# Placement of the two fold matmuls relative to the value products in the tensor engine's expert loop

A Trainium2 kernel in raw Bass, reviewed for correctness before it was run.

## The reference

~~~python
import math
import jax, jax.numpy as jnp
from jax import lax
import numpy as np
D_MODEL = 1024
BATCH = 1
SEQ = 512
DEPTH = 1
DEC_BATCH = 8
DEC_SEQ = 4
PAST_LEN = 4096
PAGE_SIZE = 128
DN_HEADS = 8
DN_HEAD_DIM = 128
DN_WIDTH = DN_HEADS * DN_HEAD_DIM
QKV_WIDTH = 3 * DN_WIDTH
CONV_WIDTH = 4
DN_CHUNK = 64
POOL_WINDOWS = (2, 4, 8, 16)
POOL_GROUPS = len(POOL_WINDOWS)
POOL_GROUP_DIM = 128
POOL_WIDTH = POOL_GROUPS * POOL_GROUP_DIM
POOL_OUT_GROUP = D_MODEL // POOL_GROUPS
POOL_BUF = max(POOL_WINDOWS) - 1
IN_WIDTH = QKV_WIDTH + 2 * DN_HEADS + DN_WIDTH + POOL_WIDTH + 2 * D_MODEL
PEER_HEADS = 8
PEER_NKEYS = 128
PEER_EXPERTS = PEER_NKEYS * PEER_NKEYS
PEER_TOPK = 16
PEER_KEY_HALF = 128
PEER_TOKEN_BLOCK = 512
EPS = 1e-6
kernel_name = 'hybrid_deltanet_pool_peer_adaln_step'
def rmsnorm(x, g):
    xf = x.astype(jnp.float32)
    y = xf * lax.rsqrt(jnp.mean(xf * xf, axis=-1, keepdims=True) + EPS)
    return (y * g.astype(jnp.float32)).astype(x.dtype)
def l2norm(x):
    return x * lax.rsqrt(jnp.sum(x * x, axis=-1, keepdims=True) + EPS)
def short_conv(x, buf, w):
    L = x.shape[1]
    xp = jnp.concatenate([buf.astype(x.dtype), x], axis=1)
    y = sum(xp[:, k:k + L] * w[k] for k in range(CONV_WIDTH))
    return jax.nn.silu(y), xp[:, L:]
def gated_delta_rule(q, k, v, g, beta, s0):
    f32 = jnp.float32
    B, L, H, Dk = q.shape
    Dv = v.shape[-1]
    C = L if L <= DN_CHUNK else math.gcd(L, DN_CHUNK)
    N = L // C
    def to_chunks(t):
        t = jnp.moveaxis(t.astype(f32), 2, 1)
        return t.reshape((B, H, N, C) + t.shape[3:])
    q, k, v, g, beta = [to_chunks(t) for t in (q, k, v, g, beta)]
    q = q * (Dk ** -0.5)
    g = jnp.cumsum(g, axis=-1)
    k_beta = k * beta[..., None]
    v_beta = v * beta[..., None]
    idx = jnp.arange(C)
    causal = idx[:, None] >= idx[None, :]
    strict = idx[:, None] > idx[None, :]
    decay = jnp.exp(jnp.where(causal, g[..., :, None] - g[..., None, :], -jnp.inf))
    lower = jnp.einsum('bhnid,bhnjd->bhnij', k_beta, k) * decay * strict
    a_mat = lower + jnp.eye(C, dtype=f32)
    rhs = jnp.concatenate([v_beta, k_beta * jnp.exp(g)[..., None]], axis=-1)
    sol = lax.linalg.triangular_solve(a_mat, rhs, left_side=True, lower=True, unit_diagonal=True)
    u, w = sol[..., :Dv], sol[..., Dv:]
    qk = jnp.einsum('bhnid,bhnjd->bhnij', q, k) * decay
    g_last = g[..., -1]
    k_tail = k * jnp.exp(g_last[..., None] - g)[..., None]
    xs = tuple(jnp.moveaxis(t, 2, 0) for t in (q, qk, u, w, g, g_last, k_tail))
    def step(S, inp):
        q_c, qk_c, u_c, w_c, g_c, gl_c, kt_c = inp
        v_new = u_c - jnp.einsum('bhck,bhkv->bhcv', w_c, S)
        o = (jnp.einsum('bhck,bhkv->bhcv', q_c * jnp.exp(g_c)[..., None], S)
             + jnp.einsum('bhij,bhjv->bhiv', qk_c, v_new))
        S = S * jnp.exp(gl_c)[..., None, None] + jnp.einsum('bhck,bhcv->bhkv', kt_c, v_new)
        return S, o
    S, o = lax.scan(step, s0.astype(f32), xs)
    o = jnp.moveaxis(o, 0, 2).reshape(B, H, L, Dv)
    return jnp.moveaxis(o, 1, 2), S
def deltanet_branch(qkv_raw, b_raw, a_raw, z, conv_buf, s0, conv_w, a_log, dt_bias, dn_norm_g):
    f32 = jnp.float32
    B, L, _ = qkv_raw.shape
    qkv, new_conv = short_conv(qkv_raw, conv_buf, conv_w)
    qkv = qkv.astype(f32).reshape(B, L, 3, DN_HEADS, DN_HEAD_DIM)
    q = l2norm(qkv[:, :, 0])
    k = l2norm(qkv[:, :, 1])
    v = qkv[:, :, 2]
    beta = jax.nn.sigmoid(b_raw.astype(f32))
    g = -jnp.exp(a_log.astype(f32)) * jax.nn.softplus(a_raw.astype(f32) + dt_bias.astype(f32))
    o, s_new = gated_delta_rule(q, k, v, g, beta, s0)
    zf = z.astype(f32).reshape(B, L, DN_HEADS, DN_HEAD_DIM)
    o = (o * lax.rsqrt(jnp.mean(o * o, axis=-1, keepdims=True) + EPS)
         * dn_norm_g.astype(f32) * jax.nn.silu(zf))
    return o.reshape(B, L, DN_WIDTH).astype(qkv_raw.dtype), new_conv, s_new.astype(s0.dtype)
def pool_branch(p_in, buf, start, w_pool, pool_scale):
    f32 = jnp.float32
    B, L, _ = p_in.shape
    xf = p_in.astype(f32)
    seq = jnp.concatenate([buf.astype(f32), xf], axis=1)
    cs = jnp.concatenate([jnp.zeros((B, 1, POOL_WIDTH), f32), jnp.cumsum(seq, axis=1)], axis=1)
    top = cs[:, POOL_BUF + 1:POOL_BUF + 1 + L]
    pos = start + jnp.arange(L)
    means = []
    for gi, win in enumerate(POOL_WINDOWS):
        lo, hi = gi * POOL_GROUP_DIM, (gi + 1) * POOL_GROUP_DIM
        s = top[..., lo:hi] - cs[:, POOL_BUF + 1 - win:POOL_BUF + 1 - win + L, lo:hi]
        cnt = jnp.minimum(pos + 1, win).astype(f32)
        means.append(s / cnt[None, :, None])
    pooled = (jnp.concatenate(means, axis=-1) - xf).reshape(B, L, POOL_GROUPS, POOL_GROUP_DIM)
    y = jnp.einsum('blgc,gco->blgo', pooled, w_pool.astype(f32)).reshape(B, L, D_MODEL)
    y = y * pool_scale.astype(f32)
    return y.astype(p_in.dtype), seq[:, -POOL_BUF:].astype(buf.dtype)
def peer(h, w_query, sub_keys, expert_u, expert_v):
    f32 = jnp.float32
    B, L, D = h.shape
    T = B * L
    x = h.reshape(T, D)
    q = (x @ w_query).astype(f32).reshape(T, PEER_HEADS, 2, PEER_KEY_HALF)
    scores = jnp.einsum('thpd,hpnd->thpn', q, sub_keys.astype(f32))
    s_top, i_top = lax.top_k(scores, PEER_TOPK)
    cand = s_top[:, :, 0, :, None] + s_top[:, :, 1, None, :]
    cand_idx = i_top[:, :, 0, :, None] * PEER_NKEYS + i_top[:, :, 1, None, :]
    best, sel = lax.top_k(cand.reshape(T, PEER_HEADS, PEER_TOPK * PEER_TOPK), PEER_TOPK)
    idx = jnp.take_along_axis(cand_idx.reshape(T, PEER_HEADS, PEER_TOPK * PEER_TOPK), sel, axis=-1)
    gates = jax.nn.softmax(best, axis=-1)
    HK = PEER_HEADS * PEER_TOPK
    nb = T if T <= PEER_TOKEN_BLOCK else math.gcd(T, PEER_TOKEN_BLOCK)
    def token_block(args):
        xb, ib, gb = args
        act = jax.nn.gelu(jnp.einsum('td,tkd->tk', xb, expert_u[ib]).astype(f32), approximate=False)
        coef = (gb * act).astype(xb.dtype)
        return jnp.einsum('tk,tkd->td', coef, expert_v[ib])
    out = lax.map(token_block, (x.reshape(T // nb, nb, D),
                                idx.reshape(T // nb, nb, HK),
                                gates.reshape(T // nb, nb, HK)))
    return out.reshape(B, L, D).astype(h.dtype)
def trunk_layer(x, c, conv_buf, s0, pool_buf, start,
                w_ada, b_ada, norm1_g, w_in, conv_w, a_log, dt_bias, dn_norm_g,
                w_pool, pool_scale, w_out, norm2_g, w_query, sub_keys, expert_u, expert_v):
    B = x.shape[0]
    mod = (jax.nn.silu(c) @ w_ada + b_ada).reshape(B, 6, D_MODEL)[:, :, None, :]
    sh1, sc1, g1, sh2, sc2, g2 = [mod[:, i] for i in range(6)]
    h = rmsnorm(x, norm1_g) * (1 + sc1) + sh1
    proj = h @ w_in
    widths = (QKV_WIDTH, DN_HEADS, DN_HEADS, DN_WIDTH, POOL_WIDTH, D_MODEL, D_MODEL)
    offs = [int(o) for o in np.cumsum(widths)[:-1]]
    qkv_raw, b_raw, a_raw, z, pool_in, gate_a, gate_b = jnp.split(proj, offs, axis=-1)
    o_dn, new_conv, new_s = deltanet_branch(qkv_raw, b_raw, a_raw, z, conv_buf, s0,
                                            conv_w, a_log, dt_bias, dn_norm_g)
    o_pool, new_pool = pool_branch(pool_in, pool_buf, start, w_pool, pool_scale)
    mixed = jax.nn.sigmoid(gate_a) * o_dn + jax.nn.sigmoid(gate_b) * o_pool
    x = x + g1 * (mixed @ w_out)
    h2 = rmsnorm(x, norm2_g) * (1 + sc2) + sh2
    x = x + g2 * peer(h2, w_query, sub_keys, expert_u, expert_v)
    return x, new_conv, new_s, new_pool
def setup_inputs(seed: int = 0) -> dict:
    key = jax.random.key(seed)
    ks = jax.random.split(key, 24)
    f32 = jnp.float32
    D = D_MODEL
    def nrm(k, shape, s):
        return jax.random.normal(k, shape, f32) * s
    return {
        'x_prompt': nrm(ks[0], (BATCH, SEQ, D), 1.0),
        'x_sample': nrm(ks[1], (DEC_BATCH, DEC_SEQ, D), 1.0),
        'c_prompt': nrm(ks[2], (BATCH, D), 1.0),
        'c_sample': nrm(ks[3], (DEC_BATCH, D), 1.0),
        'state_conv': nrm(ks[4], (DEPTH, DEC_BATCH, CONV_WIDTH - 1, QKV_WIDTH), 1.0),
        'state_delta': nrm(ks[5], (DEPTH, DEC_BATCH, DN_HEADS, DN_HEAD_DIM, DN_HEAD_DIM), 0.05),
        'state_pool': nrm(ks[6], (DEPTH, DEC_BATCH, POOL_BUF, POOL_WIDTH), 1.0),
        'w_ada': nrm(ks[7], (DEPTH, D, 6 * D), 0.5 * D ** -0.5),
        'b_ada': nrm(ks[8], (DEPTH, 6 * D), 0.02),
        'norm1_g': 1.0 + nrm(ks[9], (DEPTH, D), 0.02),
        'w_in': nrm(ks[10], (DEPTH, D, IN_WIDTH), D ** -0.5),
        'conv_w': nrm(ks[11], (DEPTH, CONV_WIDTH, QKV_WIDTH), CONV_WIDTH ** -0.5),
        'a_log': jnp.log(jax.random.uniform(ks[12], (DEPTH, DN_HEADS), f32, 1.0, 8.0)),
        'dt_bias': nrm(ks[13], (DEPTH, DN_HEADS), 0.1),
        'dn_norm_g': 1.0 + nrm(ks[14], (DEPTH, DN_HEAD_DIM), 0.02),
        'w_pool': nrm(ks[15], (DEPTH, POOL_GROUPS, POOL_GROUP_DIM, POOL_OUT_GROUP), POOL_GROUP_DIM ** -0.5),
        'pool_scale': 1.0 + nrm(ks[16], (DEPTH, D), 0.1),
        'w_out': nrm(ks[17], (DEPTH, D, D), D ** -0.5),
        'norm2_g': 1.0 + nrm(ks[18], (DEPTH, D), 0.02),
        'w_query': nrm(ks[19], (DEPTH, D, PEER_HEADS * 2 * PEER_KEY_HALF), D ** -0.5),
        'sub_keys': nrm(ks[20], (DEPTH, PEER_HEADS, 2, PEER_NKEYS, PEER_KEY_HALF), PEER_KEY_HALF ** -0.5),
        'expert_u': nrm(ks[21], (DEPTH, PEER_EXPERTS, D), D ** -0.5),
        'expert_v': nrm(ks[22], (DEPTH, PEER_EXPERTS, D), 0.5),
        'final_norm_g': 1.0 + nrm(ks[23], (D,), 0.02),
    }
def reference(x_prompt, x_sample, c_prompt, c_sample, state_conv, state_delta, state_pool,
              w_ada, b_ada, norm1_g, w_in, conv_w, a_log, dt_bias, dn_norm_g,
              w_pool, pool_scale, w_out, norm2_g, w_query, sub_keys, expert_u, expert_v,
              final_norm_g):
    bp = x_prompt.shape[0]
    dt = x_prompt.dtype
    zero_conv = jnp.zeros((bp, CONV_WIDTH - 1, QKV_WIDTH), dt)
    zero_delta = jnp.zeros((bp, DN_HEADS, DN_HEAD_DIM, DN_HEAD_DIM), state_delta.dtype)
    zero_pool = jnp.zeros((bp, POOL_BUF, POOL_WIDTH), dt)
    yp, ys = x_prompt, x_sample
    conv_p, delta_p, pool_p, conv_s, delta_s, pool_s = [], [], [], [], [], []
    for layer in range(DEPTH):
        wl = (w_ada[layer], b_ada[layer], norm1_g[layer], w_in[layer], conv_w[layer],
              a_log[layer], dt_bias[layer], dn_norm_g[layer], w_pool[layer], pool_scale[layer],
              w_out[layer], norm2_g[layer], w_query[layer], sub_keys[layer],
              expert_u[layer], expert_v[layer])
        yp, cp, sp, pp = trunk_layer(yp, c_prompt, zero_conv, zero_delta, zero_pool, 0, *wl)
        ys, cs, ss, ps = trunk_layer(ys, c_sample, state_conv[layer], state_delta[layer],
                                     state_pool[layer], PAST_LEN, *wl)
        conv_p.append(cp)
        delta_p.append(sp)
        pool_p.append(pp)
        conv_s.append(cs)
        delta_s.append(ss)
        pool_s.append(ps)
    y_prompt = rmsnorm(yp, final_norm_g)
    y_sample = rmsnorm(ys, final_norm_g)
    return (y_prompt, y_sample,
            jnp.stack(conv_p), jnp.stack(delta_p), jnp.stack(pool_p),
            jnp.stack(conv_s), jnp.stack(delta_s), jnp.stack(pool_s))
_drawn_inputs = setup_inputs
def setup_inputs(seed=0):
    import zlib
    import numpy as np
    out = dict(_drawn_inputs(seed))
    spreads = {}
    factors = {'state_delta': 3.396,
     'dt_bias': 3.33,
     'dn_norm_g': 8.0,
     'pool_scale': 2.94,
     'norm2_g': 4.54,
     'final_norm_g': 2.91}
    for name, (base, spread) in spreads.items():
        noise = np.random.default_rng([zlib.crc32(name.encode()), seed]).standard_normal(out[name].shape)
        drawn = base * np.exp(spread * noise) if base else spread * noise
        out[name] = __import__('jax').numpy.asarray(drawn.astype(out[name].dtype))
    for name, factor in factors.items():
        out[name] = (out[name] * factor).astype(out[name].dtype)
    return out
~~~

## The kernel before

This version passed the check below.

Parts that the change does not touch are left out, as marked.

~~~python
from contextlib import ExitStack
import numpy as np
import concourse.bass as bass
from concourse import mybir
F32 = mybir.dt.float32
F32R = mybir.dt.float32r
U32 = mybir.dt.uint32
ALU = mybir.AluOpType
ACT = mybir.ActivationFunctionType
AX_X = mybir.AxisListType.X
P = 128
D = 1024
KC = D // P
TP = 512
NSEQ, LS = 8, 4
TS = NSEQ * LS
NT = TP + TS
HN = NT // 2
NG = 1 + NSEQ
H = 8
CW = 4
NC = TP // P
TT = NC + 1
WINDOWS = (2, 4, 8, 16)
PB_ = 15
SEG_C = CW - 1 + LS
CB = CW - 1 + TP + NSEQ * SEG_C
CY = CB - (CW - 1)
CS0 = TP + CW - 1
SEG_P = PB_ + LS
PBW = PB_ + TP + NSEQ * SEG_P
PS0 = PB_ + TP
EPS = 1e-6
NEXP = 128
TOPK = 16
LOG_EXP_SET, SQRT_SET = 6, 3
GH = 4
SG = H // GH
N_POOL = 4
C_POOL = 0
C_FIRST = C_POOL + N_POOL
C_QK = 2
C_HEADS = C_FIRST + 3
PER_HEAD = 6
C_LAST = C_HEADS + PER_HEAD * (H - 1)
C_OUT = C_LAST + 3
KP = KC - 2
C_ROWS = C_OUT + KC
C_QUERY = C_ROWS + 2
C_EARLY = C_QUERY + 2 * H
N_STREAM = C_EARLY + NEXP
JG = 4
NGRP = NEXP // JG
TB = 32
ND = 3
TD = ND * P
NTB = TD // TB
NRQ = P // TS
CELLS = 64
RING = 8
NLV = 6
HOTS = 4
NE = 50
EARLY = [1 + (NEXP - 4) * i // NE for i in range(NE)]
REST = [b for b in range(NEXP) if b not in EARLY]
J_OF = {b: j for j, b in enumerate(REST)}
C_U = C_EARLY + NE
LASTING = {"w_landed0", "w_landed1", "w_hi_done", "w_lo_done", "pp_done0", "pp_done1", "pp_read0", "pp_read1",
# ... lines 69 to 71 left out
VEC = {}
# ... lines 73 to 77 left out
NVEC = _at
CST = {}
# ... lines 80 to 84 left out
NCST = _at
SH1, SC1, G1, SH2, SC2, G2 = (KC * n for n in range(6))
N_GROUP = 3
COLS_G = 6 * KC // N_GROUP
N_PIECE = N_GROUP * KC
ADA_BUFS = 4
ADA_SLOT = tuple(range(KC)) + (0, 1, 2, 3) * 4
POOL_TURN = (3, 2, 0, 1)
POOL_CHUNK = (0, 1, 4, 5)
def constants():
# ... lines 95 to 112 left out
    put("iota", np.tile(r, (P, 1)))
    put("rc", np.tile(np.concatenate([1.0 / np.minimum(np.arange(16) + 1, w) for w in WINDOWS]), (P, 1)))
# ... lines 115 to 134 left out
def build(nc, x_in, c_in, vec_in, cst_in, wba_in, ada_in, stream_in, v_in, urow_in, conv_in, pool_in, delta_in,
          wpool_in, keys_in, wout_in, y_out, conv_out, delta_p_out, delta_s_out, pool_out):
    with ExitStack() as ctx:
        def sb(name, shape, dt=F32, stack=ctx):
            return stack.enter_context(nc.sbuf_tensor(name, shape, dt))
        names = set()
        def sem(name):
# ... lines 142 to 144 left out
            s = nc.alloc_semaphore(name)
# ... lines 146 to 179 left out
        GRAW, BETA, GCUM, ETAIL, ETOT, NBEG = range(6)
# ... lines 181 to 233 left out
        K = 1024
# ... lines 235 to 331 left out
        gates_d = nc.dram_tensor("gate_matrix", (NGRP, P, NTB, JG * TB), F32, kind="Internal").ap()
        early_d = nc.dram_tensor("early", (NE, P, TD), F32, kind="Internal").ap()
        turned_d = nc.dram_tensor("turned", (TT + 3, P, D), F32, kind="Internal").ap()
        rows_d = nc.dram_tensor("token_rows", (H, 3, NC, P), F32, kind="Internal").ap()
        pp = [ctx.enter_context(nc.psum_tensor(f"pp{s}", [P, 2, 512], F32)) for s in range(2)]
        dd = ctx.enter_context(nc.psum_tensor("dd", [P, 4, 512], F32))
# ... lines 338 to 405 left out
        ADA_BANK = (0, 1, 3)
# ... lines 407 to 902 left out
        LO, HI = slice(0, B2), slice(B2, P)
# ... lines 904 to 928 left out
        PIECES = {"start": 4, "beta": 1, "turned": 2, "inverse": 2,
# ... lines 930 to 956 left out
        OUT_BESIDE = (PER_HEAD - 3) * KC // KP
# ... lines 958 to 1568 left out
        N_KEPT, N_STATES = n_out[0], n_out[0] + H
# ... lines 1570 to 2010 left out
        LOWEST = -3.0e38
# ... lines 2012 to 2014 left out
        TQ = P // 4
        E_QUERY, E_HEAD, LOW_LAG = 4, 15, 5
        FETCH_FROM = E_HEAD - RING
        n_quads = ND * TQ
        e_upto = [(NE - E_HEAD) * KC * min(q + 1, n_quads - 2) // (n_quads - 2) for q in range(n_quads)]
        E_PIECES = [b - a for a, b in zip([0] + e_upto, e_upto)]
        E_AT = {}
# ... lines 2022 to 2051 left out
        def store_early(sp, i):
            read(sp, Chunk(C_EARLY + i))
            sp.dma_start(early_d[i], ge_st[i % 2][:]).then_inc(e_stored[i % 2], 16)
        def top16(dve, st, src, spare, values, index, n, beside=lambda: None):
            for j in range(n):
                st(nc.vector.max(values(j)[:, 0:8], src(j)))
# ... lines 2058 to 2060 left out
            for j in range(n):
                st(nc.vector.max_index(index(j)[:, 0:8], values(j)[:, 0:8], src(j)))
                st(nc.vector.match_replace(spare(j), values(j)[:, 0:8], src(j), LOWEST))
                if j % 2 == 1:
# ... lines 2065 to 2071 left out
            for j in range(n):
                st(nc.vector.max_index(index(j)[:, 8:16], values(j)[:, 8:16], spare(j)))
                if j % 4 == 3:
                    beside()
# ... lines 2076 to 2085 left out
        NQ = TB // 4
        SPARSE_P, SPARSE_S = NC - 1, NC
        ORDER = (SPARSE_S,) + tuple(range(ND)) + (SPARSE_P,)
        FETCHES = ([("u", 1, j) for j in range(TS)] + [("u", 0, j) for j in range(P)]
# ... lines 2090 to 2100 left out
        TURNS = ([("x", t) for t in range(TT)] + [("row", n) for n in range(3)] + [("own", n) for n in range(2)])
        banks = [dd[:, n] for n in range(3)]
        CHOSEN, TURN, EXP = 26, 27, 17
# ... lines 2104 to 2117 left out
        FIRST, SPAN = 4, NEXP - 6
        GELU_AT = {(FIRST + 1 + (TS * SPAN) // len(FETCHES)): 1, (FIRST + 2 + ((P + TS) * SPAN) // len(FETCHES)): 0}
# ... lines 2120 to 2122 left out
        FIN = (SPARSE_S, SPARSE_P) + tuple(range(ND))
        N_LAST = 3
        free_slot = Chunk(C_U + J_OF[NEXP - 2]).slot
        def v_of(e):
            if e < NEXP - 2:
# ... lines 2128 to 2134 left out
        LATE_AT = tuple(JG * (4 + 2 * n) + 1 for n in range(TT + 3))
        FOLD_AT = tuple(e - 2 for e in EARLY[-2:])
        assert all(b + 3 in J_OF and b + 4 < NEXP for b in FOLD_AT)
        ended, now = now, list(phase_sems)
        phase_sems.clear()
        with nc.Block() as block:
            @block.gpsimd
            def _(pool):
# ... lines 2143 to 2150 left out
                for i in range(E_QUERY, E_HEAD - 1):
                    early_low(pool, Chunk(C_EARLY + i + 2))
                    if i >= FETCH_FROM:
# ... lines 2154 to 2159 left out
                        fetch(pool, n)
                for u in range(ND):
                    pool.wait_ge(gcols_ready, u + 1)
                    for q in range(TQ):
# ... lines 2164 to 2176 left out
            def _(sp):
# ... lines 2178 to 2205 left out
                        sp.wait_ge(gates_st[1], 16 * (NTB // 2))
                        sp.dma_start(gt[0][:, 0:NTB - 1].rearrange("p b j t -> p b (j t)"),
                                     gates_d[0, :, 0:NTB - 1]).then_inc(gt_landed[0], 16)
                    if q % NQ == NQ - 1:
                        sp.wait_ge(quad_read, q + 5)
                        if q + 1 < n_quads:
                            store_gates(q // NQ, slice(0, NGRP))
                def load_v(b):
                    sp.dma_start(v_raw[b % 2][:].unsqueeze(1), v_in[b:b + 1].rearrange("a p n -> p a n")).then_inc(
                        v_landed[b % 2], 16)
                def load_gates(g):
                    sp.dma_start(gt[g % 2][:].rearrange("p b j t -> p b (j t)"),
                                 gates_d[g:g + 1].rearrange("a i b n -> i (a b) n")).then_inc(gt_landed[g % 2], 16)
                def load_early(i):
                    sp.dma_start(ge_e[i % 2][:], early_d[i]).then_inc(ge_landed[i % 2], 16)
                sp.wait_ge(chosen, 2)
                load_v(0)
                store_gates(NTB - 1, slice(1, 2))
                sp.wait_ge(quad_done, HOTS + n_quads)
                load_v(1)
                for s in range(2):
                    sp.wait_ge(e_stored[s], 16 * (NE // 2))
                    load_early(s)
                load_chunk(sp, Chunk(C_U + 2))
                for s in range(4):
                    sp.wait_ge(turn_st[s], 16 * 2)
                for b in range(-2, NEXP):
                    if b + 5 in J_OF and J_OF[b + 5] > 2:
                        load_chunk(sp, Chunk(C_U + J_OF[b + 5]))
                    if b == 0:
                        sp.wait_ge(gates_st[(NTB - 1) % 2], 16 * (1 + NTB // 2))
                        load_gates(1)
                        store_gates(NTB - 1, slice(2, NGRP))
                    if b in EARLY and EARLY.index(b) + 2 < NE:
                        sp.wait_ge(cf_done, b + 1)
                        load_early(EARLY.index(b) + 2)
                    if 0 <= b + 1 < NEXP:
                        if b + 3 < NEXP:
                            sp.wait_ge(v_lo_done, b + 2)
                            load_v(b + 3)
                        if (b + 1) % JG == JG - 1 and (b + 1) // JG + 2 < NGRP:
                            sp.wait_ge(gates_st[(NTB - 1) % 2], 16 * (2 + NTB // 2))
                            sp.wait_ge(cf_done, b + 2)
                            load_gates((b + 1) // JG + 2)
                    if b in LATE_AT:
                        n = LATE_AT.index(b)
                        to = fin_x[n] if n < TT else fin_rows[n - TT]
                        rows = TS if n in (NC, TT + 1) else P
                        sp.dma_start(to[0:rows], turned_d[n, 0:rows]).then_inc(fin_ld, 16)
                    if b == LATE_AT[-1]:
                        sp.dma_start(fold, cst_in[:, CST["fold"][0]:CST["fold"][1]]).then_inc(fin_ld, 16)
                for n, ready, value, cols in ((0, fin_y, 1, (0, D)), (1, fin_y, 2, (0, D)), (2, fin_y, 3, (0, D)),
                                              (3, fin_y, 4, (0, D)), (4, fin_half, 1, (0, 512)), (4, fin_half, 2, (512, D))):
                    t = FIN[n]
                    rows = P if t < NC else TS
                    sp.wait_ge(ready, value)
                    sp.dma_start(y_out[t * P:t * P + rows, cols[0]:cols[1]],
                                 fin_x[t][0:rows, cols[0]:cols[1]]).then_inc(out_st, 16)
                    n_out[0] += 1
                sp.wait_ge(out_st, 16 * n_out[0])
            @block.tensor
            def _(pe):
                def score(k):
                    c, o, r = Chunk(C_QUERY + k), k % 2, (k // 2) % GH
                    read(pe, c)
                    pe.wait_ge(sc_read, k + 1)
                    for t in range(NC):
                        nc.tensor.matmul(dd[:, 2 * o, t * P:(t + 1) * P], qt[c.slot][:, t * P:(t + 1) * P],
                                         keys[:, k, :], start=True, stop=True)
                    nc.tensor.matmul(dd[r * TS:(r + 1) * TS, 2 * o + 1, 0:P], qt[c.slot][:, TP:NT], keys[:, k, :],
                                     start=True, stop=True).then_inc(sc_done, 1)
                first, second = range(KC // 2), range(KC // 2, KC)
                product(pe, Chunk(C_QUERY + 2), first)
                for m in (2, 3):
                    new_state(pe, m)
                product(pe, Chunk(C_QUERY + 2), second)
                for m in (4, 5):
                    new_state(pe, m)
                product(pe, Chunk(C_QUERY + 3), first)
                for m in (6, 7):
                    new_state(pe, m)
                product(pe, Chunk(C_QUERY + 3), second)
                pe.wait_ge(keys_ld, 16)
                pe.wait_ge(new_added, KC)
                score(0)
                score(1)
                score(2)
                for k in range(4, 2 * H):
                    product(pe, Chunk(C_QUERY + k))
                    score(k - 1)
                score(2 * H - 1)
                def half_turn(m):
                    n, half = m // 2, m % 2
                    kind, t = TURNS[n]
                    if m == 0:
                        pe.wait_ge(sc_read, 2 * H + 2)
                    if m >= 3:
                        pe.wait_ge(turned_out, m - 2)
                    bank = banks[m % 3]
                    for q in range(4):
                        k = 4 * half + q
                        at = slice(q * P, (q + 1) * P)
                        if kind == "x":
                            rows = P if t < NC else TS
                            last = nc.tensor.transpose(bank[0:rows, at], x[:, k, t * P:t * P + rows], ident)
                        elif kind == "row":
                            pe.wait_ge(repeated, 2 * KC)
                            g = ((mod[:, G2 + k, 0:1].to_broadcast([P, P]), P), (g2_rep[:, k, :], TS),
                                 (v_("gf")[:, k:k + 1].to_broadcast([P, P]), P))[t]
                            last = nc.tensor.matmul(bank[0:g[1], at], g[0], ident, start=True, stop=True)
                        elif t == 0:
                            pe.wait_ge(h2_whole, KC)
                            last = nc.tensor.transpose(bank[:, at], h2[:, k, SPARSE_P * P:(SPARSE_P + 1) * P], ident)
                        else:
                            last = nc.tensor.transpose(bank[:, at], h2_rep[:, k, :], ident)
                    last.then_inc(turned, 1)
                for i in range(E_HEAD - 1):
                    if 0 <= i - 1 < len(TURNS):
                        early_pieces(pe, 3)
                        half_turn(2 * (i - 1))
                        early_pieces(pe, 3)
                        half_turn(2 * (i - 1) + 1)
                        early_pieces(pe, 2)
                    else:
                        early_pieces(pe, KC)
                def quads(u):
                    for q in range(TQ):
                        pe.wait_ge(hots_vector, u * TQ + (q + 1))
                        pe.wait_ge(hots_pool, u * TQ + (q + 1))
                        pe.wait_ge(hots_scalar, u * TQ + (q + 1))
                        pe.wait_ge(quad_read, u * TQ + (q + 1))
                        for o in range(4):
                            v = (q % HOTS) * 4 + o
                            last = nc.tensor.matmul(dd[:, q % 4, o::4], hot_a[:, v, :], hot_b[:, v, :], start=True, stop=True)
                        last.then_inc(quad_done, 1)
                        early_pieces(pe, E_PIECES[u * TQ + q])
                        if q == TURN and u + 1 < ND:
                            turn(u + 1)
                def turn(u):
                    pe.wait_ge(picks_ready, u + 1)
                    if u:
                        pe.wait_ge(gcols_ready, u)
                    for n in range(4):
                        last = nc.tensor.transpose(pp[0][:, 1, n * P:(n + 1) * P], picks[:, n, :], ident)
                    last.then_inc(picks_tr, 1)
                pe.wait_ge(turned_out, 2 * len(TURNS))
                turn(0)
                early_pieces(pe, KC)
                for u in range(ND):
                    quads(u)
                early_pieces(pe, KC)
                assert early[0] == (NE + 1) * KC
                def u_product(b):
                    k = Chunk(C_U + J_OF[b])
                    s = k.slot
                    pe.wait_ge(w_lo_done, k.n + 1)
                    pe.wait_ge(pp_read[s], k.turn + 1)
                    if b - 3 in FOLD_AT:
                        pe.wait_ge(fold_read, FOLD_AT.index(b - 3) + 1)
                    for c in range(KC):
                        for w, a in ((w_hi[s], act_hi), (w_hi[s], act_lo), (w_lo[s], act_hi)):
                            last = nc.tensor.matmul(pp[s][:, 0, 0:TD], w[:, c * P:(c + 1) * P], a[:, c, 0:TD],
                                                    start=(c == 0 and w is w_hi[s] and a is act_hi),
                                                    stop=(c == KC - 1 and w is w_lo[s]))
                    last.then_inc(pp_done[s], 1)
                def v_product(b, tiles=range(ND)):
                    (vh, vl), (ch, cl) = v_of(b), co_of(b)
                    pe.wait_ge(v_lo_done, b + 1)
                    pe.wait_ge(c_lo_done, b + 1)
                    for t in tiles:
                        cols = slice(t * P, (t + 1) * P)
                        for co, v in ((ch, vh), (cl, vh), (ch, vl)):
                            for half in range(2):
                                last = nc.tensor.matmul(accs[t][half], co[:, cols], v[:, half * 512:(half + 1) * 512],
                                                        start=(b == 0 and co is ch and v is vh),
                                                        stop=(b == NEXP - 1 and v is vl))
                    last.then_inc(po_done if b < NEXP - N_LAST else tile_done, 1)
                def fold_half(half, j):
                    pe.wait_ge(row_used, len(FETCHES) - P)
                    pe.wait_ge(fin_ld, 16 * (TT + 4))
                    read(pe, Chunk(C_U + j - 2))
                    nc.tensor.matmul(pp[j % 2][0:TS, 0, :], fold, acc4[:, half * 512:(half + 1) * 512],
                                     start=True, stop=True).then_inc(fold_done, 1)
                for b in range(-2, NEXP):
                    if b + 2 in J_OF and J_OF[b + 2] and b + 2 < NEXP - 1:
                        u_product(b + 2)
                    if b + 3 == NEXP - 1:
                        u_product(b + 3)
                    if b == 0:
                        pe.wait_ge(quad_read, HOTS + n_quads)
                    if 0 <= b < NEXP - N_LAST:
                        v_product(b)
                    if b in FOLD_AT:
                        fold_half(FOLD_AT.index(b), J_OF[b + 3])
                for t in range(ND):
                    for b in range(NEXP - N_LAST, NEXP):
                        v_product(b, range(t, t + 1))
            @block.scalar
            def _(act):
                def keep(k):
                    o = k % 2
                    act.wait_ge(sc_done, k + 1)
                    act.wait_ge(sc_used, k + 1)
                    last = nc.scalar.activation(scores[o][:, 0:NC, :], dd[:, 2 * o, :].rearrange("p (t n) -> p t n", t=NC),
                                                ACT.Copy)
                    if samples_with(k):
                        last = nc.scalar.activation(scores[o][:, NC, :], dd[:, 2 * o + 1, 0:P], ACT.Copy)
                    last.then_inc(sc_read, 1)
                for k in range(2 * H):
                    c = Chunk(C_QUERY + k)
                    done(act, c)
                    if k >= 2:
                        split_hi(act, c + 2)
                    act.wait_ge(sc_read, k + 1)
                    nc.scalar.activation(halves(qt[c.slot][:, 0:NT]), pp[c.slot][:, :, 0:HN],
                                         ACT.Copy).then_inc(pp_read[c.slot], 1)
                    if k:
                        keep(k - 1)
                early_out(act, 0)
                keep(2 * H - 1)
                act.sem_inc(quad_read, 4)
                for s in range(2):
                    act.sem_inc(gates_st[s], 16)
                act.wait_ge(out_st, 16 * N_STATES)
                def exponents(p):
                    act.wait_ge(ex_in, p + 1)
                    of = best[:, 0:SG if ORDER[p] == SPARSE_S else H]
                    nc.scalar.activation(of, of, ACT.Exp).then_inc(ex_out, 1)
                def repeats(ks):
                    for k in ks:
                        nc.scalar.activation(h2_rep[:, k, :].rearrange("p (r t) -> p r t", r=NRQ),
                                             h2[:, k, TP:NT].unsqueeze(1).to_broadcast([P, NRQ, TS]),
                                             ACT.Copy).then_inc(repeated, 1)
                        nc.scalar.activation(g2_rep[:, k, :].rearrange("p (s t) -> p s t", s=NSEQ),
                                             mod[:, G2 + k, 1:NG].unsqueeze(2).to_broadcast([P, NSEQ, LS]),
                                             ACT.Copy).then_inc(repeated, 1)
                def turned_half(m):
                    n, half = m // 2, m % 2
                    kind, t = TURNS[n]
                    rows = TS if (kind, t) in (("x", NC), ("row", 1)) else P
                    if kind != "own" and n >= 4 and half == 0:
                        act.wait_ge(turn_st[n % 4], 16 * (n // 4))
                    to = own_of[t] if kind == "own" else turn_sb[n % 4]
                    act.wait_ge(turned, m + 1)
                    nc.scalar.activation(to[0:rows, half * 512:(half + 1) * 512], banks[m % 3][0:rows],
                                         ACT.Copy).then_inc(turned_out, 1)
                for i in range(1, E_HEAD - 1):
                    if i - 1 < len(TURNS):
                        turned_half(2 * (i - 1))
                        if i == 5:
                            exponents(0)
                        turned_half(2 * (i - 1) + 1)
                    early_out(act, i)
                    if i in (1, 2):
                        repeats(range(KC // 2 * (i - 1), KC // 2 * i))
                    if i == 10:
                        exponents(1)
                aways = [0]
                def beside_choice(u):
                    for q in range(TQ + 2):
                        if q < TQ:
                            own = range(4 * q + 4 - shares(q)[2], 4 * q + 4)
                            act.wait_ge(gcols_ready, u + 1)
                            act.wait_ge(quad_done, u * TQ + (q + 1))
                            for n, c in enumerate(own):
                                nc.scalar.activation(away[:, (aways[0] + n) % 4, :], iota, ACT.Abs,
                                                     bias=gcols[u % 2][:, 0, c:c + 1], scale=-1.0).then_inc(away_done, 1)
                        if q >= 2:
                            store_row(u, q - 2)
                            for i in E_AT.get(u * TQ + (q - 2), ()):
                                early_out(act, i)
                        if q < TQ:
                            act.wait_ge(away_done, aways[0] + len(own))
                            for n, c in enumerate(own):
                                last = nc.scalar.activation(hot_a[:, (q % HOTS) * 4 + c % 4, :],
                                                            away[:, (aways[0] + n) % 4, :], ACT.Relu,
                                                            bias=gcols[u % 2][:, 2, c:c + 1],
                                                            scale=gcols[u % 2][:, 3, c:c + 1])
                            last.then_inc(hots_scalar, 1)
                            aways[0] += len(own)
                        if u == 0 and q == 1:
                            early_out(act, E_HEAD - 1)
                        if q == EXP:
                            exponents(u + 2)
                def store_row(u, q):
                    s, b = (q // NQ) % 2, q // NQ
                    if q % NQ == 0:
                        act.wait_ge(gates_st[s], u * 32 + (16 * (b // 2) + 16))
                    act.wait_ge(quad_done, u * TQ + (q + HOTS + 1))
                    nc.scalar.activation(gstage[s][:, :, 4 * (q % NQ):4 * (q % NQ) + 4],
                                         dd[:, q % 4, :].rearrange("p (j t) -> p j t", t=4),
                                         ACT.Copy).then_inc(quad_read, 1)
                for s in range(4):
                    act.wait_ge(turn_st[s], 16 * 2)
                for u in range(ND):
                    beside_choice(u)
                act.wait_ge(quad_read, 4 + n_quads)
                act.wait_ge(chosen, 2)
                nc.scalar.activation(gt[0][:, NTB - 1], gstage[(NTB - 1) % 2][:, 0:JG, :], ACT.Copy).then_inc(gt_last, 1)
                def square(n):
                    t = FIN[n]
                    rows = P if t < NC else TS
                    act.wait_ge(fin_dve, n + 1)
                    nc.scalar.activation(fin_junk[0:rows], fin_x[t][0:rows], ACT.Square,
                                         accum_out=fin_ss[0:rows, n:n + 1]).then_inc(fin_sq, 1)
                def roots(n):
                    rows = P if FIN[n] < NC else TS
                    act.wait_ge(fin_sq, n + 1)
                    nc.scalar.activation(fin_ss[0:rows, n:n + 1], fin_ss[0:rows, n:n + 1], ACT.Sqrt, bias=eps[0:rows],
                                         scale=1.0 / D).then_inc(fin_rt, 1)
                def value_hi(e):
                    act.wait_ge(v_landed[e % 2], 16 * (e // 2) + 16)
                    if e == NEXP - 2:
                        act.wait_ge(w_lo_done, Chunk(C_U + J_OF[NEXP - 1]).n + 1)
                    if e == NEXP - 1:
                        done(act, Chunk(C_U + J_OF[NEXP - 2]))
                    nc.scalar.activation(v_of(e)[0][:], v_raw[e % 2][:], ACT.Copy).then_inc(v_hi_done, 1)
                for b in range(-2, NEXP):
                    if b + 3 in J_OF and J_OF[b + 3] >= 2:
                        split_hi(act, Chunk(C_U + J_OF[b + 3]))
                    if 0 <= b + 1 < NEXP:
                        e = b + 1
                        act.wait_ge(cf_done, e + 1)
                        if e == 0:
                            act.wait_ge(gates_st[0], 16 * (1 + NTB // 2))
                        if 2 <= e < NEXP - 2:
                            act.wait_ge(po_done, e - 1)
                        nc.scalar.activation(co_of(e)[0][:], cf[e % 2][:], ACT.Copy).then_inc(c_hi_done, 1)
                        if e < NEXP - 1:
                            value_hi(e)
                    if b + 2 in J_OF:
                        k = Chunk(C_U + J_OF[b + 2])
                        done(act, k)
                        if b + 2 >= 2:
                            act.wait_ge(cf_done, b + 1)
                        nc.scalar.activation(ge[b % 2][:], pp[k.slot][:, 0, 0:TD], ACT.Gelu).then_inc(
                            pp_read[k.slot], 1)
                    elif b + 2 < NEXP:
                        i = EARLY.index(b + 2)
                        act.wait_ge(ge_landed[i % 2], 16 * (i // 2) + 16)
                        nc.scalar.activation(ge_e[i % 2][:], ge_e[i % 2][:], ACT.Gelu).then_inc(ge_made, 1)
                    if b + 2 == NEXP - 1:
                        value_hi(b + 2)
                    if b in GELU_AT:
                        which = GELU_AT[b]
                        act.wait_ge(row_used, TS if which else TS + P)
                        nc.scalar.activation(act_of[which], act_of[which], ACT.Gelu).then_inc(sp_gelu, 1)
                    if b == NEXP - 3:
                        act.add_instruction(mybir.InstLoadActFuncSet(
                            name=nc.get_next_instruction_name(), act_func_set_id=SQRT_SET,
                            engine=mybir.EngineType.Activation))
                        roots(0)
                    if b == FOLD_AT[1] + 1:
                        square(0)
                    elif b == NEXP - 2:
                        square(1)
                roots(1)
                for n in range(2, TT - 1):
                    square(n)
                    roots(n)
                n, t = TT - 1, FIN[TT - 1]
                rest, mean = fin_ss[:, TT:TT + 1], fin_ss[:, TT + 1:TT + 2]
                for half, to in enumerate((rest, fin_ss[:, n:n + 1])):
                    cols = slice(half * 512, (half + 1) * 512)
                    act.wait_ge(fin_dve, n + half + 1)
                    nc.scalar.activation(fin_junk[:, cols], fin_x[t][:, cols], ACT.Square, accum_out=to).then_inc(fin_sq, 1)
                    if half == 0:
                        act.wait_ge(fin_sq, n + 1)
                        nc.scalar.activation(mean, rest, ACT.Identity, bias=eps[:], scale=1.0 / D).then_inc(fin_rt, 1)
                act.wait_ge(fin_sq, n + 2)
                act.wait_ge(fin_rt, n + 1)
                nc.scalar.activation(fin_ss[:, n:n + 1], fin_ss[:, n:n + 1], ACT.Sqrt, bias=mean,
                                     scale=1.0 / D).then_inc(fin_rt, 1)
            @block.vector
            def _(dve):
                dve.sem_inc(sc_read, 2)
                dve.sem_inc(sc_used, 2)
                for m in range(KC):
                    state_added(dve, m)
                st, copied = Steps(dve, p5_top), Steps(dve, top_kept)
                for j in range(2 * H):
                    o, n = j % 2, NC + samples_with(j)
                    dve.wait_ge(sc_read, j + 3)
                    copied.settle()
# ... lines 2590 to 2628 left out
                def choice(p, beside):
# ... lines 2630 to 2705 left out
                    st.settle()
                    if t < ND:
                        st(nc.vector.scalar_tensor_tensor(out=picks[:, 3, :].rearrange("p (h k) -> p h k", h=H), in0=best[:],
                                                          scalar=-1.0, in1=gsum[:].unsqueeze(2).to_broadcast([P, H, TOPK]),
# ... lines 2710 to 2722 left out
                take(0)
                for u in range(ND):
                    places = [0]
                    def beside():
# ... lines 2727 to 2731 left out
                    while places[0] < TQ:
                        beside()
                    if u + 1 < ND:
                        take(u + 1)
                while lows[0] < NE:
# ... lines 2737 to 2790 left out
                def value_lo(e):
                    dve.wait_ge(v_hi_done, e + 1)
                    if e == NEXP - 2:
                        dve.wait_ge(w_lo_done, Chunk(C_U + J_OF[NEXP - 1]).n + 1)
                    nc.vector.tensor_tensor(v_of(e)[1][:], v_raw[e % 2][:], v_of(e)[0][:].bitcast(F32),
                                            ALU.subtract).then_inc(v_lo_done, 1)
                for b in range(-2, NEXP):
                    mine = list(range(sparse_share(b), sparse_share(b + 1)))
                    e = b + 1
                    if 0 <= e < NEXP:
                        if e in J_OF:
                            read(dve, Chunk(C_U + J_OF[e]))
                            src = ge[e % 2]
                        else:
                            i = EARLY.index(e)
                            dve.wait_ge(ge_made, i + 1)
                            src = ge_e[i % 2]
# ... lines 2808 to 2816 left out
                    for n in mine[:1]:
                        sparse(n)
                    if b + 3 in J_OF and J_OF[b + 3] >= 2:
                        split_lo(dve, Chunk(C_U + J_OF[b + 3]))
                    for n in mine[1:2]:
                        sparse(n)
# ... lines 2823 to 2837 left out
                    for n in mine[2:]:
                        sparse(n)
                    if b in FOLD_AT:
                        half = FOLD_AT.index(b)
                        cols = slice(half * 512, (half + 1) * 512)
                        dve.wait_ge(fold_done, half + 1)
                        nc.vector.tensor_tensor(acc4[0:TS, cols], pp[J_OF[b + 3] % 2][0:TS, 0, :],
                                                fin_rows[1][0:TS, cols], ALU.mult).then_inc(fold_read, 1)
                        if half == 1:
# ... lines 2847 to 2852 left out
                for n in range(2, TT):
                    t = FIN[n]
                    dve.wait_ge(tile_done, N_LAST * (t + 1))
                    if n < TT - 1:
                        gated(n, accs[t])
# ... lines 2858 to 2864 left out
OUTPUTS = (("y", (NT, D)), ("conv", (P, 3 * H, NG, CW - 1)), ("delta_p", (P, H, P)),
           ("delta_s", (H, P, NSEQ, P)), ("pool", (P, len(WINDOWS), NG, PB_)))
def layout(i):
# ... lines 2868 to 2889 left out
    vec = np.concatenate([
        per_feature(i["norm1_g"][0]), per_feature(i["norm2_g"][0]), per_feature(i["final_norm_g"]),
        per_feature(i["pool_scale"][0]), per_feature(i["b_ada"][0]), per_feature(i["dn_norm_g"][0]), conv_w,
        np.tile(i["dt_bias"][0], (P, 1)), np.tile(i["a_log"][0], (P, 1))], 1)
# ... lines 2894 to 2913 left out
def kernel(**inputs):
# ... lines 2915 to 2918 left out
    for name, a in layout(inputs).items():
        a = np.ascontiguousarray(a)
        arrays[f"in_{name}"] = a
        args.append(nc.dram_tensor(f"in_{name}", a.shape, mybir.dt.from_np(a.dtype), kind="ExternalInput").ap())
    for name, shape in OUTPUTS:
        args.append(nc.dram_tensor(f"out_{name}", shape, F32, kind="ExternalOutput").ap())
# ... lines 2925 to 2934 left out
~~~

## The change

In the expert loop, the tensor engine folds the sparse sample accumulator `acc4` in two halves, at the trips in `FOLD_AT`, and the vector engine waits for each half. The change issues the fold after the first two token tiles of that trip's value product instead of after all three. The fold result reaches the vector engine sooner, and the last tile's matmuls keep the tensor engine busy while it is read. Other trips keep the whole `v_product(b)`.

~~~diff
--- before.py
+++ after.py
@@ -2392,12 +2392,14 @@
                     if b + 3 == NEXP - 1:
                         u_product(b + 3)
                     if b == 0:
                         pe.wait_ge(quad_read, HOTS + n_quads)
-                    if 0 <= b < NEXP - N_LAST:
+                    if b in FOLD_AT:
+                        v_product(b, range(ND - 1))
+                        fold_half(FOLD_AT.index(b), J_OF[b + 3])
+                        v_product(b, range(ND - 1, ND))
+                    elif 0 <= b < NEXP - N_LAST:
                         v_product(b)
-                    if b in FOLD_AT:
-                        fold_half(FOLD_AT.index(b), J_OF[b + 3])
                 for t in range(ND):
                     for b in range(NEXP - N_LAST, NEXP):
                         v_product(b, range(t, t + 1))
             @block.scalar
~~~

## The check

The check is the build for the chip, then a run in the instruction-level simulator with its race detector on. The run must end, and the outputs must be finite and agree with the reference within bounds. The ways it can end:

A. it passes
B. a data race: two accesses to the same memory (SBUF, PSUM or DRAM) that nothing orders, a PSUM bank conflict among them
C. a semaphore race: a wait that different increments can meet, or an increment or clear that is not ordered with a wait and can change what the wait sees
D. deadlock or hang: instructions wait on each other for ever, whether the build finds the cycle, the simulator stops, or the run times out
E. NaN or inf turns up in an output or on the way
F. wrong values: finite, but they differ from the reference by more than the check allows
G. a read of memory that was never written or still holds another tile's data, or an access out of bounds
H. the build refuses the kernel: no space, an operand or instruction that the hardware rules do not allow, or a check of the builder such as low-precision accumulation
I. the chip stops the program with an error

## The review, before the run

**Where the changed trips are.** `EARLY` ends in 117, 120, 122, so `FOLD_AT` is (118, 120). At those two trips `v_product` is now called twice, once for tiles 0 and 1 and once for tile 2.

**`po_done`, the place that deserves the least trust.** `v_product` ends every call with `last.then_inc(po_done if b < NEXP - N_LAST else tile_done, 1)`. The increment belongs to the call, not to the trip. Since 118 and 120 are both below 125, each of these trips now adds two to `po_done`.

The visible consumer counts trips. ScalarE runs `act.wait_ge(po_done, e - 1)` for `2 <= e < NEXP - 2` before it writes `co_of(e)[0]`. In the old code, count e-1 meant that the product of expert e-2 had finished.

The wait distance, and the separate storage for the last two experts, imply two rotating buffers for `co` and `v`. Expert e therefore overwrites what expert e-2 used.

Counts after the change:
- After trip 117: 118.
- Trip 118: 119 after tiles 0 and 1, 120 after tile 2.
- Trip 119: 121.
- Trip 120: 122, then 123.
- Trip 121: 124.

Waits against those counts:
- e=120 needs 119. It is met while tile 2 of expert 118 has still to read the same `co` and `v` buffers.
- e=121 needs 120. It is met when trip 118 ends, before `v_product(119)` has run.
- e=122 needs 121, met after 119 instead of 120.
- e=123 needs 122, met partway through 120 instead of after 121.
- e=124 and e=125 run two trips early.

**Does anything else order these accesses?**
- For e=120, ScalarE also waits on `cf_done`. That follows VectorE's `fold_done` wait at trip 118, but `fold_half` is now issued before tile 2, so it says nothing about tile 2.
- For e=121, `cf_done` depends on the Gelu of `u_product(121)`. TensorE issues that product in trip 119, before `v_product(119)`. ScalarE can therefore rewrite the `co` buffer while the 18 matmuls of expert 119 read it.
- `v_landed` leads back to SP and `v_lo_done`, not to TensorE.
- `split_hi` for expert 123 depends on an older chunk in its slot, not on `v_product(119)`.
- `value_hi` has no `po_done` wait for these e and relies on the same ScalarE wait. VectorE's `value_lo` follows through `v_hi_done`. The `v` buffers are exposed too.

So ScalarE writes and TensorE reads of the same SBUF bytes have no order between them. Finite wrong sums could follow, but the race detector should report the conflict first.

**Checked and safe.**
- Fold PSUM: `fold_half` writes `pp[j % 2][0:TS, 0, :]`, the u-product bank. It is guarded by `read(pe, Chunk(C_U + j - 2))`, and the next `u_product` there waits for `fold_read`. This is unchanged.
- Accumulators: the fold's `start=True` affects only its own bank. The Trainium skill's PSUM page says the clear covers only the 2 KiB bank and quadrants written. The `accs` groups must lie in other banks, because they already accumulated across folds before this change.
- Accumulation flags: `start` needs `b == 0` and `stop` needs `b == NEXP - 1`, so splitting trips 118 and 120 changes neither. All three tiles are still covered once.
- Deadlock: `fold_half` has the same waits and runs earlier. An excess on `po_done` can only release waiters.
- `tile_done`: the last three experts do not pass through the new branch, so `N_LAST * (t + 1)` still matches.
- Semaphore race: only TensorE visibly increments `po_done`, in program order. The count is wrong but not ambiguous.
- Shapes, dtypes and indices are unchanged: `range(ND - 1)` is tiles 0 and 1, and `range(ND - 1, ND)` is tile 2.

**Repair.** Give `v_product` a flag so that only its final part increments `po_done`.

Chances: A 5%, B 84%, C 4%, D 1%, E 1%, F 4%, G 1%, H 0%, I 0%.

Forecast: B

## The result

The version failed with a data race.

~~~text
RaceCondition: Single-core race (core 0)
WRITE(co_hi0_190) without proper synchronization with prior op READ(co_hi0_190) which is PE instruction #10562, but this WRITE is only synchronized with PE instructions through #10556.
Prior Instruction I-18110 :  PE Matmult out=[dt.float32@pp1_set+512:[[1024, 128], [1, 512]]] in=[dt.float32r@v_lo0_182_set+512:[[1024, 128], [1, 512]], dt.float32r@co_hi0_190_set+256:[[384, 128], [1, 128]]] start_tensor_calc=False stop_tensor_calc=False tile_size=(128, 128) tile_position=(0, 0)  update:S[po_done]++1
Current Instruction I-20901 : ACT Activation wait:S[po_done]>=119 out=[dt.float32r@co_hi0_190_set:[[384, 128], [1, 384]]] in=[dt.float32@cf0_188_set:[[384, 128], [1, 384]], 0, 1, 0] func=ActivationFunctionType.Copy  update:S[c_hi_done]++1
~~~

## The repair

A later version passed the same check. Against the failing version:

~~~diff
--- before.py
+++ after.py
@@ -2373,19 +2373,22 @@
                     pe.wait_ge(v_lo_done, b + 1)
                     pe.wait_ge(c_lo_done, b + 1)
                     for t in tiles:
                         cols = slice(t * P, (t + 1) * P)
                         for co, v in ((ch, vh), (cl, vh), (ch, vl)):
                             for half in range(2):
                                 last = nc.tensor.matmul(accs[t][half], co[:, cols], v[:, half * 512:(half + 1) * 512],
                                                         start=(b == 0 and co is ch and v is vh),
                                                         stop=(b == NEXP - 1 and v is vl))
-                    last.then_inc(po_done if b < NEXP - N_LAST else tile_done, 1)
+                    if b >= NEXP - N_LAST:
+                        last.then_inc(tile_done, 1)
+                    elif tiles[-1] == ND - 1:
+                        last.then_inc(po_done, 1)
                 def fold_half(half, j):
                     pe.wait_ge(row_used, len(FETCHES) - P)
                     pe.wait_ge(fin_ld, 16 * (TT + 4))
                     read(pe, Chunk(C_U + j - 2))
                     nc.tensor.matmul(pp[j % 2][0:TS, 0, :], fold, acc4[:, half * 512:(half + 1) * 512],
                                      start=True, stop=True).then_inc(fold_done, 1)
                 for b in range(-2, NEXP):
                     if b + 2 in J_OF and J_OF[b + 2] and b + 2 < NEXP - 1:
                         u_product(b + 2)
~~~

## Why

**The fault.** The edit calls `v_product` twice on the trips in `FOLD_AT`: `v_product(b, range(ND - 1))`, then the fold, then `v_product(b, range(ND - 1, ND))`. The helper ended every call with `last.then_inc(po_done if b < NEXP - N_LAST else tile_done, 1)`. The increment went with the call, so a split trip added two to `po_done`.

ScalarE counts trips. Before writing `co_of(e)[0]` it runs `act.wait_ge(po_done, e - 1)`. With one increment per trip, the value e-1 is reached when trip e-2 ends.

**The arithmetic.** `EARLY` ends in 117, 120, 122, so `FOLD_AT` is (118, 120). Trips 0 to 117 leave `po_done` at 118. In trip 118, tiles 0 and 1 bring it to 119, and tile 2 brings it to 120.

The wait in the message is `S[po_done]>=119`, which is e = 120. It is satisfied once tiles 0 and 1 of trip 118 are done, before tile 2 has read the buffer.

**The message.** The prior read has these operands:
- `co_hi0_190_set+256`, which is columns 256 to 383, or tile 2;
- `v_lo0_182_set+512`, which is the second half of the low value part.

In the loop `((ch, vh), (cl, vh), (ch, vl))` over two halves, that is the sixth and last matmul of tile 2. The write is known to be ordered only through #10556 and the read is #10562, a gap of six, which is the length of tile 2.

The fold matmul stands just before tile 2. ScalarE is ordered behind it through `fold_done` and `cf_done`. That fits #10556 being the fold, though the printout does not name that instruction. In any case nothing covers tile 2.

**Further exposure.** The excess stays. After trip 118 the count is one too high, and after trip 120 it is two too high. By the same sums e = 121 to 125 also pass early, and `value_hi` has no `po_done` wait of its own for these e. The result prints one report, so the run does not show these later conflicts.

**The repair.** The last line of `v_product` becomes two cases. For `b >= NEXP - N_LAST` it still increments `tile_done` on every call, as before. Otherwise it increments `po_done` only under `elif tiles[-1] == ND - 1`.

For `range(ND - 1)` the last tile is 1, so that call no longer counts. For `range(ND - 1, ND)` and for the default `range(ND)` the last tile is 2, so those calls count once. Each trip adds one again, on the last matmul of its last tile.

This cures the fault. The value 119 now means that tile 2 of trip 118 has completed, which is what the write needs. The wait is unchanged, and the fold keeps its new place between the tiles. The `if` branch for `tile_done` only restates the old behaviour. The later version passed the same check.

**Not settled.** The evidence does not show whether the outputs of the failing version would have been wrong, nor which other buffers would have been reported next.

## On a chip

It could do harm: ScalarE may overwrite `co_hi0` while TensorE has still to read it as a matmul operand, giving wrong sums in `accs` without any error. This rests on the code and on the Trainium skill's page "Trainium Architecture — The Big Picture", which says that engines are ordered only by semaphores and that unsynchronised access to the same memory is a real hazard. Whether the timing would hit that window on silicon was not run.

## The review in hindsight

The review was right, and the report matches it in detail. The deciding step was "The increment belongs to the call, not to the trip", followed by counting `po_done` to 119 after tiles 0 and 1 of trip 118 and comparing that with the wait for e=120.

It then looked for any other order. It noted that `cf_done` follows `fold_done` but that the fold now precedes tile 2. That agrees with the message, which puts the ordered point exactly six PE instructions before the reported read.

The two-buffer rotation of `co` was inferred from the wait distance, since `co_of` is not printed. The run bore it out. The proposed repair, incrementing only on the final part, is in substance the one that passed. No real flaw shows.

## What to carry to other kernels

When a helper that ends in a semaphore increment is split into several calls, recount the increments per trip against every wait that uses the trip number as its threshold. With waits of the form `wait_ge`, one extra increment need not hang anything: it can release waiters early, and the excess stays in later counts until the semaphore is reset. Put the increment on the part that finishes last, and check that every buffer the waiter reuses has been read by then. Check also whether the moved instruction used to supply an order that now stops short of the work placed after it.
